# A change to a kernel

A Trainium2 kernel in Tile. Each change is traced through the code before it is run; then its result is given, and at the end why.

## The inputs

From the reference program:

~~~python
D_MODEL = 1024
BATCH = 1
SEQ = 1024
DEPTH = 2
DEC_BATCH = 1
DEC_SEQ = 64
PAST_LEN = 1024
CHUNK = 64
N_EVEN = (DEPTH + 1) // 2
N_ODD = DEPTH // 2
D_POOL = D_MODEL // 2
POOL_WINDOWS = (2, 4, 8, 16)
N_POOL_GROUPS = len(POOL_WINDOWS)
POOL_GROUP = D_POOL // N_POOL_GROUPS
POOL_STATE = max(POOL_WINDOWS) - 1
D_RNN = D_MODEL // 2
N_RNN_BLOCKS = 8
RNN_BLOCK = D_RNN // N_RNN_BLOCKS
CONV_WIDTH = 4
RG_C = 8.0
HEAD_DIM = 64
N_Q_HEADS = D_MODEL // HEAD_DIM
N_KV_HEADS = 4
GROUP = N_Q_HEADS // N_KV_HEADS
WINDOW = 128
N_MEM = 256
N_MEM_HEADS = 4
MEM_HEAD_DIM = D_MODEL // N_MEM_HEADS
D_FF = 4 * D_MODEL
EPS = 1e-6
NEG_INF = -1e30
kernel_name = 'hybrid_stream_pool_rglru_swa_step'
~~~

The reference program's inputs, by name, type and shape:

~~~text
x_prompt: float32 [1, 1024, 1024]
x_sample: float32 [1, 64, 1024]
state_pool: float32 [1, 1, 15, 512]
state_conv: float32 [1, 1, 3, 512]
state_lru: float32 [1, 1, 512]
cache_swa_k: float32 [1, 1, 128, 4, 64]
cache_swa_v: float32 [1, 1, 128, 4, 64]
cache_mem_k: float32 [2, 1, 256, 4, 256]
cache_mem_v: float32 [2, 1, 256, 4, 256]
mem_prompt: float32 [1, 256, 1024]
norm_mix: float32 [2, 1024]
norm_cross: float32 [2, 1024]
norm_mem: float32 [2, 1024]
norm_mlp: float32 [2, 1024]
norm_final: float32 [1024]
w_in_even: float32 [1, 1024, 1536]
conv_w: float32 [1, 4, 512]
conv_b: float32 [1, 512]
w_rg_a: float32 [1, 8, 64, 64]
b_rg_a: float32 [1, 512]
w_rg_x: float32 [1, 8, 64, 64]
b_rg_x: float32 [1, 512]
rg_lambda: float32 [1, 512]
pool_w: float32 [1, 4, 128, 128]
pool_scale: float32 [1, 512]
w_out_even: float32 [1, 1024, 1024]
w_qkv_odd: float32 [1, 1024, 1536]
attn_sinks: float32 [1, 16]
w_o_odd: float32 [1, 1024, 1024]
w_mq: float32 [2, 1024, 1024]
w_mk: float32 [2, 1024, 1024]
w_mv: float32 [2, 1024, 1024]
w_mo: float32 [2, 1024, 1024]
w_up: float32 [2, 1024, 4096]
w_down: float32 [2, 4096, 1024]
~~~

## The kernel

This version passes the check below. Parts that the changes do not touch are left out, as marked.

~~~python
from contextlib import ExitStack
import concourse.bass as bass
import concourse.tile as tile
from concourse import mybir
from concourse.masks import make_identity
F32 = mybir.dt.float32
F32R = mybir.dt.float32r
AF = mybir.ActivationFunctionType
OP = mybir.AluOpType
AX = mybir.AxisListType
D = 1024
KC = D // 128
NT1 = 512
NT2 = 576
T = NT1 + NT2
WIDTH = (NT1, NT2)
# ... lines 17 to 26 left out
U11, U21, U22, T1, T2, T3, T4, U12 = range(8)
S2, S3, S4, S1 = range(4)
SEVEN = [
    ((0, 0), U11, ((0, 0), (0, 1), (1, 0), (1, 1)), "add"),
    ((1, 1), T4, ((1, 0),), "subtract"),
    (S3, T3, ((1, 0), (1, 1)), "add"),
    (S1, T1, ((0, 1), (1, 1)), "add"),
    (S2, T2, ((0, 1), (1, 0), (1, 1)), "add"),
    (S4, U22, ((0, 1),), "add"),
    ((0, 1), U21, ((0, 0),), "add"),
]
TH = T // 2
def body(ctx, tc, I, O):
# ... lines 40 to 44 left out
    def f32(ap):
        return ap.bitcast(F32)
# ... lines 47 to 50 left out
    hpp = ctx.enter_context(tc.tile_pool(name="hpp", bufs=8))
    nrm = ctx.enter_context(tc.tile_pool(name="nrm", bufs=1))
    scr = ctx.enter_context(tc.tile_pool(name="scr", bufs=1, space=bass.MemoryType.DRAM))
# ... lines 54 to 64 left out
    def cols(w, c0, n, k0=0, nk=KC):
        ncols = w.shape[-1]
        return [(slice(0, 128), None, dram(w, k0 * 128 * ncols + c0, [[ncols, 128], [128 * ncols, nk], [1, n]]))]
    def q_cols(w, p, g):
        ncols = w.shape[-1]
        return [(slice(0, 128), h, dram(w, (8 * p + 4 * h + g) * 64, [[ncols, 128], [128 * ncols, KC], [1, 64]]))
                for h in range(2)]
    def o_rows(w, n):
        ncols = w.shape[-1]
        out = []
        for h in range(2):
            for p in range(2):
                src = dram(w, (8 * p + 4 * h) * 64 * ncols + n * 128, [[ncols, 64], [64 * ncols, 4], [1, 128]])
                out.append((slice(64 * h, 64 * h + 64), p, src))
        return out
    plan = []
    for l in range(2):
        for j in range(4):
            for c in range(2):
                plan.append((("mk", l, 2 * j + c), "n", cols(I["w_mk"][l], (2 * j + c) * 128, 128)))
            for i in range(2):
                plan.append((("mv", l, j, i), "d", cols(I["w_mv"][l], j * 256, 256, 4 * i, 4)))
    def plan_dense(w, order, tag):
        for n in order:
            plan.append(((tag, n), "n", cols(w, n * 128, 128)))
    IN_ORDER = [4, 8, 0, 5, 9, 1, 6, 10, 2, 7, 3, 11]
    def plan_cross(l):
        for s in range(2):
            plan_dense(I["w_mq"][l], range(8), ("mq", l, s))
            plan_dense(I["w_mo"][l], range(8), ("mo", l, s))
    def plan_mlp(l):
        stops.append(len(plan))
        w = I["w_down"][l]
        for m, (q, *_) in enumerate(SEVEN):
            for g in range(8):
                if isinstance(q, int):
                    src = sums[l][g][:, q]
                else:
                    src = dram(w, (4 * g + q[1]) * 128 * D + q[0] * 512, [[D, 128], [256 * D, 2], [1, 512]])
                plan.append((("down", l, m, g), "s", [(slice(0, 128), None, src)]))
    stops = []
    sums = [[scr.tile([128, 4, 2, 512], F32, name=f"sums{l}_{g}") for g in range(8)] for l in range(2)]
    plan_dense(I["w_in_even"][0], IN_ORDER, ("in", 0))
    plan_dense(I["w_in_even"][0], IN_ORDER[:3], ("in", 1))
    plan_dense(I["w_out_even"][0], range(8), ("out", 0))
    plan_dense(I["w_in_even"][0], IN_ORDER[3:], ("in", 1))
    plan_dense(I["w_out_even"][0], range(8), ("out", 1))
    plan_cross(0)
    plan_mlp(0)
    for s in range(2):
        plan_dense(I["w_qkv_odd"][0], (8, 9, 10, 11), ("kv", s))
        for pg in range(8):
            plan.append(((("q", s), pg), "q", q_cols(I["w_qkv_odd"][0], pg // 4, pg % 4)))
        for n in range(8):
            plan.append(((("wo", s), n), "o", o_rows(I["w_o_odd"][0], n)))
    plan_cross(1)
    plan_mlp(1)
    class Weights:
        def __init__(self):
            self.loaded, self.split, self.used = 0, 0, 0
# ... lines 125 to 127 left out
        def load(self):
            if self.loaded >= self.stop or self.staged >= self.room:
                return False
            key, kind, pieces = plan[self.loaded]
            self.staged += 1
            st = wst.tile([128, 1024], F32, tag="st", name="st")
            for rows, part, src in pieces:
                if kind == "n":
                    dst = st.rearrange("p (k n) -> p k n", n=128)
                elif kind == "d":
                    dst = st.rearrange("p (k n) -> p k n", n=256)
                elif kind == "s":
                    dst = st.rearrange("p (k n) -> p k n", n=512)
                elif kind == "q":
                    dst = st.rearrange("p (k h n) -> p k h n", h=2, n=64)[:, :, part]
                else:
                    dst = st.rearrange("p (q k n) -> p q k n", q=2, n=128)[rows, part]
                nc.sync.dma_start(dst, src)
            self.stage[self.loaded] = st
            self.loaded += 1
            return True
        def do_split(self):
            st = self.stage.pop(self.split)
            key, kind, pieces = plan[self.split]
# ... lines 152 to 155 left out
            act.activation(wt[:, 0], st, AF.Copy)
            dve.tensor_tensor(wt[:, 1], st, f32(wt[:, 0]), OP.subtract)
            self.tiles[self.split] = wt
            self.staged -= 1
            self.split += 1
        def ahead(self, n=2):
            while self.split < min(self.used + n, self.stop):
                while self.load():
                    pass
                if plan[self.split][1] == "s" and self.more is None:
                    return
                self.do_split()
            while self.load():
                pass
        def resume(self, l, room):
            self.stop, self.room = (stops + [len(plan)])[l + 1], room
        def get(self, key):
            assert plan[self.used][0] == key, (plan[self.used][0], key)
            if self.used not in self.tiles:
                self.ahead()
            wt = self.tiles.pop(self.used)
            self.used += 1
# ... lines 178 to 187 stand in the diff
            small, big = [], []
            for k in ks:
                h, l = rhs(k)
                wh, wl = wt[:, 0, k, c0:c0 + 128], wt[:, 1, k, c0:c0 + 128]
                small += [(wl, h), (wh, l)]
                big.append((wh, h))
            terms += small + big
        product(ps, terms, [])
    def split(h, l, src, on_act=True):
        if on_act:
            act.activation(h, src, AF.Copy)
        else:
            dve.tensor_copy(h, src)
        dve.tensor_tensor(l, src, f32(h), OP.subtract)
    class Pair:
        def __init__(self, whole=True):
            self.h, self.l = [], []
            if whole:
                self.more()
                self.more()
        def more(self):
            self.h.append(hpp.tile([128, 4, NT2], F32R, tag="hp", name="hpH"))
            self.l.append(hpp.tile([128, 4, NT2], F32R, tag="hp", name="hpL"))
        def at(self, c, c0=0, n=None, rows=slice(0, 128)):
            n = NT2 - c0 if n is None else n
            return (self.h[c // 4][rows, c % 4, c0:c0 + n], self.l[c // 4][rows, c % 4, c0:c0 + n])
        def rhs(self, c0, n):
            return lambda k: self.at(k, c0, n)
# ... lines 216 to 225 left out
    x = [[xpool.tile([128, WIDTH[s]], F32, name=f"x{s}_{c}") for c in range(KC)] for s in range(2)]
    class Norm:
        def __init__(self, s, g, pair=True, plain=False):
            self.s, self.g, self.plain = s, g, plain
            self.n = WIDTH[s]
            self.rc = self.rb = None
            self.count = 0
            self.pair = Pair() if pair and not plain else None
            self.out = None if pair else [hpp.tile([128, 4, NT2], F32, tag="hp", name="yT") for _ in range(2)]
            if pair or plain:
                self.ss = nrm.tile([128, NT2], F32, tag="ss", name="ss", bufs=1)
            else:
                self.ss = hpp.tile([128, 4, NT2], F32, tag="hp", name="ssT")[:, 0]
        def chunk(self, c):
            xc, n = x[self.s][c], self.n
            g = gcol[:, c, self.g:self.g + 1]
            if self.plain:
                pass
            elif self.pair is not None:
                h, l = self.pair.at(c, 0, n)
                act.activation(h, xc, AF.Copy, scale=g)
                dve.scalar_tensor_tensor(l, xc, g, f32(h), OP.mult, OP.subtract)
            else:
                act.activation(self.out[c // 4][:, c % 4, :n], xc, AF.Copy, scale=g)
            self.count += 1
            if self.count == 1:
                act.activation(self.ss[:, :n], xc, AF.Square)
            else:
                sq = nrm.tile([128, NT2], F32, tag="sq", name="sq", bufs=1)
                act.activation(sq[:, :n], xc, AF.Square)
                dve.tensor_tensor(self.ss[:, :n], self.ss[:, :n], sq[:, :n], OP.add)
        def columns(self, bank=t_bank):
# ... lines 258 to 265 left out
            self.rc = nrm.tile([128, 8], F32, tag="rc", name="rc", bufs=2)
            rc = self.rc
            for m, b0, b1 in ((128, 0, 4), (64, 4, nb)):
                if b1 > b0:
                    dve.tensor_scalar(rc[:m, b0:b1], ps[:m, b0:b1], 1.0 / D, EPS, op0=OP.mult, op1=OP.add)
                    pool.tensor_tensor(rc[:m, b0:b1], rc[:m, b0:b1], mhalf[:m, b0:b1], OP.pow)
        def rows(self, bank=t_bank):
            if self.rb is not None:
# ... lines 274 to 276 left out
            self.rb = nrm.tile([128, NT2], F32, tag="rb", name="rb", bufs=2)
# ... lines 278 to 280 left out
            act.activation(self.rb[:, :512], ps, AF.Copy)
            if n > 512:
                ps = bank()
                pe.transpose(ps[:, :64], self.rc[:64, 4:5].to_broadcast([64, 128]), ident[:64, :64])
                act.activation(self.rb[:, 512:n], ps[:, :64], AF.Copy)
    def load_vectors(p):
        v1 = p.tile([NCOL, D], F32, name="v1")
        for i, nm in ((G_MEM, "norm_mem"), (G_MIX, "norm_mix"), (G_CROSS, "norm_cross"), (G_MLP, "norm_mlp")):
            pool.dma_start(v1[i:i + 2], I[nm])
        pool.dma_start(v1[G_FIN:G_FIN + 1], I["norm_final"][None, :])
        v2 = p.tile([NV, 512], F32, name="v2")
        for i, ap in ((V_CONVW, I["conv_w"][0]), (V_CONVB, I["conv_b"]), (V_BA, I["b_rg_a"]), (V_BX, I["b_rg_x"]),
                      (V_LAM, I["rg_lambda"]), (V_PSC, I["pool_scale"]), (V_SCONV, I["state_conv"][0, 0]),
                      (V_SLRU, I["state_lru"][0]), (V_SPOOL, I["state_pool"][0, 0])):
            pool.dma_start(v2[i:i + ap.shape[0]], ap)
        raw = p.tile([128, 16], F32, name="sinks")
        pool.dma_start(raw, dram(I["attn_sinks"], 0, [[0, 128], [1, 16]]))
        for h in range(2):
            dve.tensor_copy(sink[64 * h:64 * h + 64, 0], raw[64 * h:64 * h + 64, h::2])
# ... lines 300 to 302 left out
        ps = t_bank()
# ... lines 304 to 306 left out
        ps = t_bank()
# ... lines 308 to 310 left out
    def load_x(s):
        xp = I["x_prompt"][0]
        xs = I["x_sample"][0]
        nat = []
        for b in range(4):
            if b % 2 == 0:
                t = hpp.tile([128, 4, NT2], F32, tag="hp", name="xn").rearrange("p a b -> p (a b)")
            nat.append(t[:, b % 2 * D:b % 2 * D + D])
            pool.dma_start(nat[b], xp[START[s] + 128 * b:START[s] + 128 * b + 128, :])
        if s:
            t = hpp.tile([128, 4, NT2], F32, tag="hp", name="xn").rearrange("p a b -> p (a b)")
            nat.append(t[:, :D])
            pool.dma_start(nat[4][:64], xs)
        yield
        for c in range(KC):
# ... lines 326 to 328 left out
            act.activation(x[s][c][:, :512], ps, AF.Copy)
# ... lines 330 to 333 left out
            yield
    kvd = {}
    def memory_load(p):
        mn = p.tile([128, 2, D], F32, name="memn")
        gm = p.tile([2, D], F32, name="memg")
        nc.sync.dma_start(gm, I["norm_mem"])
        nc.sync.dma_start(mn[:, 0], I["mem_prompt"][0, :128])
        W.load()
        nc.sync.dma_start(mn[:, 1], I["mem_prompt"][0, 128:])
        W.load()
        ps = t_bank()
# ... lines 345 to 349 left out
        for b in range(2):
            for c in range(KC):
                at = 256 * (c % 2) + 128 * b
                pe.transpose(banks[c // 2][:, at:at + 128], mn[:, b, c * 128:(c + 1) * 128], ident)
        return mn, banks, gT
    def factors(p, mn):
        ms = p.tile([128, 2], F32, name="mems")
        junk = hpp.tile([128, 4, NT2], F32, tag="hp", name="junk").rearrange("p a b -> p (a b)")[:, :D]
        for b in range(2):
            act.activation(junk, mn[:, b], AF.Square, accum_out=ms[:, b:b + 1])
        dve.tensor_scalar(ms, ms, 1.0 / D, EPS, op0=OP.mult, op1=OP.add)
        pool.tensor_tensor(ms, ms, mhalf[:, :2], OP.pow)
        rb = p.tile([128, 256], F32, name="memrb")
        ps = mm_bank()
        for b in range(2):
            pe.transpose(ps[:, 128 * b:128 * b + 128], ms[:, b:b + 1].to_broadcast([128, 128]), ident)
        act.activation(rb, ps[:, :256], AF.Copy)
        return ms, rb
    def memory_kv(p, mn, banks, gT):
        mT = p.tile([128, KC, 256], F32, name="memT")
        for l in range(2):
            mh = p.tile([128, KC, 256], F32R, tag="mh", name="mh", bufs=1)
            ml = p.tile([128, KC, 256], F32R, tag="ml", name="ml", bufs=1)
            for c in range(KC):
                g = gT[:, c, l:l + 1]
                src = mT[:, c] if l else banks[c // 2][:, 256 * (c % 2):256 * (c % 2) + 256]
                act.activation(mh[:, c], src, AF.Copy, scale=g)
                dve.scalar_tensor_tensor(ml[:, c], src, g, f32(mh[:, c]), OP.mult, OP.subtract)
                if l == 0 and c % 2:
                    dve.tensor_copy(mT[:, c - 1:c + 1].rearrange("p a b -> p (a b)"), banks[c // 2])
            if l == 0:
                ms, rb = factors(p, mn)
            for j in range(4):
                kT = p.tile([128, 2, 256], F32, tag="kT", name="kT", bufs=2)
                nat = p.tile([128, 2, 256], F32, tag="mnat", name="mnat", bufs=3)
                for c in range(2):
                    wt = W.get(("mk", l, 2 * j + c))
                    ps = mm_bank()
                    dense(ps[:, :256], wt, 0, KC, lambda k: (mh[:, k], ml[:, k]))
                    dve.tensor_tensor(kT[:, c], ps[:, :256], rb, OP.mult)
                    W.ahead()
# ... lines 391 to 395 left out
                act.activation(nat.rearrange("p a b -> p (a b)"), pt, AF.Copy)
                pool.dma_start(O["mem_k_p"][l, 0, :, j, :].rearrange("(m p) d -> p m d", p=128), nat)
                kvd[l, 0, j] = scr.tile([128, 2, 256], F32, name=f"kT{l}_{j}")
# ... lines 399 to 401 left out
                for i in range(2):
                    wt = W.get(("mv", l, j, i))
                    for b in range(2):
                        for k in range(4):
                            h, lo = (t[:, 4 * i + k, b * 128:b * 128 + 128] for t in (mh, ml))
                            terms = ((lo, wt[:, 0, k]), (h, wt[:, 1, k]), (h, wt[:, 0, k]))
# ... lines 408 to 416 left out
    class Mixer:
# ... lines 418 to 472 left out
        def scaled(self, dst, pad, s, b, ps, rb):
            b0, bn = b
            for o, n, q in self.pieces(s):
                lo, hi = max(o, b0), min(o + n, b0 + bn)
                if lo < hi:
                    at = lo + pad * (q + 1)
                    dve.tensor_tensor(dst[:, at:at + hi - lo], ps[:, lo - b0:hi - b0], rb[:, lo:hi], OP.mult)
# ... lines 480 to 485 left out
        def project(self, s, norm):
            rb = None
            for idx, n in enumerate(IN_ORDER):
# ... lines 489 to 494 left out
                if idx == 0:
                    norm.rows()
                    rb = norm.rb
# ... lines 498 to 525 left out
        def rnn_chunk(self, s, c, U, job):
# ... lines 527 to 583 left out
            while job.gate is None:
                yield "wait"
# ... lines 586 to 588 left out
            while not self.open[s]:
                yield "wait"
# ... lines 591 to 596 left out
        def pool_chunk(self, s, g, U):
# ... lines 598 to 609 left out
            for k in range(g + 1):
                nxt = p.tile([128, 606], F32, tag=f"A{k % 2}", name=f"A{k % 2}", bufs=1)
                st = 1 << k
                dve.tensor_tensor(nxt[:, lo + st:L], cur[:, lo + st:L], cur[:, lo:L - st], OP.add)
                cur, lo = nxt, lo + st
                if k % 2:
                    yield
            yield
            d = p.tile([128, NT2], F32, tag="d", name="d", bufs=1)
            win = 2 << g
            for o, n, q in self.pieces(s):
                at = o + 15 * (q + 1)
                dve.scalar_tensor_tensor(d[:, o:o + n], cur[:, at:at + n], 1.0 / win, U[:, at:at + n], OP.mult,
                                         OP.subtract)
            if s == 0:
                dve.tensor_tensor(d[:, :16], cur[:, 15:31], self.invc[:, g], OP.mult)
                dve.tensor_tensor(d[:, :16], d[:, :16], U[:, 15:31], OP.subtract)
# ... lines 627 to 629 left out
            split(dh[:, :n], dl[:, :n], d[:, :n])
            yield
            while not self.open[s]:
                yield "wait"
# ... lines 634 to 636 left out
            for b0, bn in BLOCKS[s]:
                ps = s_bank()
                product(ps[:, :bn], [(pl[:, g], dh[:, b0:b0 + bn]), (ph[:, g], dl[:, b0:b0 + bn])],
                        [(ph[:, g], dh[:, b0:b0 + bn])])
                yh, yl = y.at(g, b0, bn)
                act.activation(yh, ps[:, :bn], AF.Copy, scale=sc)
                dve.scalar_tensor_tensor(yl, ps[:, :bn], sc, f32(yh), OP.mult, OP.subtract)
            yield
        def states(self):
            p = self.p
            for q, suffix in ((0, "p"), (1, "s")):
# ... lines 648 to 651 left out
                act.activation(o, ps[:19], AF.Copy)
# ... lines 653 to 657 left out
    class Queue:
        def __init__(self):
            self.jobs = []
        def add(self, job):
            self.jobs.append(job)
        def step(self, n=1):
            for _ in range(n):
                for job in list(self.jobs):
                    said = next(job.gen, "end")
# ... lines 667 to 671 left out
        def drain(self):
            while self.jobs:
                self.step()
    def project_back(s, key, pair, queue=None, order=None, spare=0, then=None):
        for n in range(8):
            wt = W.get((key, n))
            for b0, bn in BLOCKS[s]:
# ... lines 679 to 681 left out
                dve.tensor_tensor(xs, xs, ps[:, :bn], OP.add)
            W.ahead()
# ... lines 684 to 687 left out
    def cross(l, s, norm, p, then):
# ... lines 689 to 691 left out
        def load_kv(j, which, q):
            if j < 4 and q <= s:
# ... lines 694 to 700 left out
                else:
                    cache = I[("cache_mem_k", "cache_mem_v")[which]]
# ... lines 703 to 709 left out
                split(h, lo, src)
                kvt[j, which, q] = t
        def query(j):
            qh = p.tile([128, 2, NT2], F32R, tag="qh", name="qh", bufs=1)
            ql = p.tile([128, 2, NT2], F32R, tag="ql", name="ql", bufs=1)
            for c in range(2):
                wt = W.get((("mq", l, s), 2 * j + c))
                pss = []
                for b0, bn in BLOCKS[s]:
                    ps = mm_bank()
                    dense(ps[:, :bn], wt, 0, KC, norm.pair.rhs(b0, bn))
                    pss.append((b0, bn, ps))
                if j == 0 and c == 0:
                    norm.rows()
                W.ahead()
                for b0, bn, ps in pss:
                    q32 = p.tile([128, 512], F32, tag="q32", name="q32", bufs=1)
                    dve.scalar_tensor_tensor(q32[:, :bn], ps[:, :bn], 1.0 / 16.0, norm.rb[:, b0:b0 + bn], OP.mult,
                                             OP.mult)
                    split(qh[:, c, b0:b0 + bn], ql[:, c, b0:b0 + bn], q32[:, :bn])
                if c == 0:
                    yield
            st["q", j] = (qh, ql)
        groups = [(0, [(0, 128), (128, 128)]), (0, [(256, 128), (384, 128)])]
        if s:
            groups.append((1, [(512, 64)]))
        def scores(j):
            qh, ql = st["q", j]
            ps_of = []
            for q, bl in groups:
                kv = kvt[j, 0, q]
                ps = s_bank()
                for i, (t0, m) in enumerate(bl):
                    small, big = [], []
                    for c in range(2):
                        a, b = qh[:, c, t0:t0 + m], ql[:, c, t0:t0 + m]
                        small += [(b, kv[:, 0, c]), (a, kv[:, 1, c])]
                        big.append((a, kv[:, 0, c]))
                    product(ps[:m, i * 256:(i + 1) * 256], small, big)
# ... lines 749 to 759 left out
                ps_of.append(pr)
            st["p", j] = ps_of
        def flip(j):
            prs = st.pop(("p", j))
            t = p.tile([128, 2, 2, NT2], F32R, tag="tp", name="tp", bufs=1)
            for m in range(2):
# ... lines 766 to 768 left out
                split(t[:, 0, m, :512], t[:, 1, m, :512], pt)
            if s:
# ... lines 771 to 773 left out
                split(t[:, 0, :, 512:], t[:, 1, :, 512:], pt[:, :128].rearrange("p (m t) -> p m t", m=2))
            st["t", j] = t
        def values(j):
# ... lines 777 to 780 left out
            for c in range(2):
                kv = kvt[j, 1, 0]
                ps = mm_bank()
                small, big = [], []
                for k in range(2):
                    vh, vl = (kv[:, i, k, c * 128:(c + 1) * 128] for i in range(2))
                    a, b = (t[:, i, k, :512] for i in range(2))
                    small += [(vl, a), (vh, b)]
                    big.append((vh, a))
                product(ps, small, big)
                oh, ol = o.at(2 * j + c, 0, 512)
                split(oh, ol, ps)
            if s:
                kv = kvt[j, 1, 1]
                ps = mm_bank()
                for c in range(2):
                    at = 128 * c
                    terms = []
                    for k in range(2):
                        vh, vl = (kv[:, i, k, c * 128:(c + 1) * 128] for i in range(2))
                        terms += [(ps[:, at:at + 128].rearrange("p (i t) -> p i t", i=2), vh, t[:, :, k, 512:]),
                                  (ps[:, at + 64:at + 128], vl, t[:, 0, k, 512:])]
                    for i, (dst, a, b) in enumerate(terms):
                        pe.matmul(dst, a, b, start=i == 0, stop=i == len(terms) - 1)
                o32 = p.tile([128, 2, 2, 64], F32, tag="o32", name="o32", bufs=1)
                act.activation(o32.rearrange("p c i t -> p (c i t)"), ps[:, :256], AF.Copy)
                pool.tensor_tensor(o32[:, :, 0], o32[:, :, 0], o32[:, :, 1], OP.add)
                for c in range(2):
                    oh, ol = o.at(2 * j + c, 512, 64)
                    split(oh, ol, o32[:, c, 0])
        for which, q in ((0, 0), (0, 1), (1, 0), (1, 1)):
            load_kv(0, which, q)
        for j in range(4):
            q = query(j)
            next(q)
            if j:
                load_kv(j, 1, 0)
                flip(j - 1)
            next(q, None)
            load_kv(j + 1, 0, 0)
            if j:
                values(j - 1)
# ... lines 823 to 845 stand in the diff
        t = hpp.tile([128, 4, NT2], F32R, tag="hp", name="uhl").rearrange("p a b -> p (a b)")
        h, lo = (t[:, 2 * TH * i:2 * TH * i + 2 * TH] for i in range(2))
        split(h, lo, ur.rearrange("p a b -> p (a b)"))
        return t[:, :4 * TH].rearrange("p (i k t) -> p i k t", i=2, k=2)
    def operands(s, g, nm, raw, ops, alloc):
        h = WIDTH[s] // 2
        def scaled(dst, k0, t):
# ... lines 853 to 892 stand in the diff
                if r == 2:
                    order = [1, 2, 6, 5, 4, 3, 7]
                elif r + 1 == len(self.rounds):
                    order = [1, 6, 5, 2, 4, 7, 3]
                self.slots += [(r, m) for m in order]
            first, last = {}, {}
            for i, (r, m) in enumerate(self.slots):
                w = 7 * self.rounds[r][0] + STREAM.index(WT[m])
                first.setdefault(w, i)
# ... lines 902 to 908 stand in the diff
            self.wp, self.st = [], {}
        def load(self, k, odd):
            if k < len(self.streams):
                st = wst.tile([128, 1024], F32, tag="st", name="st")
                w, n = I["w_up"][self.l], 2 * self.streams[k] + odd
                nc.sync.dma_start(st.rearrange("p (k n) -> p k n", n=128), cols(w, n * 128, 128)[0][2])
                self.st[k, odd] = st
        def weights(self, w):
            k, j = divmod(w, 7)
            name = STREAM[j]
            even, odd = self.st[k, 0], self.st[k, 1]
            lo, hi = slice(0, 512), slice(512, 1024)
            src = {"A22": odd[:, hi], "A11": even[:, lo], "S2": even[:, lo], "S1": odd[:, hi], "A12": even[:, hi],
                   "S3": odd[:, lo], "S4": even[:, hi]}[name]
            if len(self.wp) == j:
                if j % 2 == 0:
                    self.pair = wpp.tile([128, 2, 1024], F32R, tag="wp", name="wp") if j < 6 else self.one
                self.wp.append(self.pair[:, :, 512 * (j % 2):512 * (j % 2) + 512])
            split(self.wp[j][:, 0], self.wp[j][:, 1], src)
            if name == "A11":
                pool.tensor_tensor(odd[:, hi], odd[:, lo], odd[:, hi], OP.add)
                pool.tensor_tensor(odd[:, lo], even[:, lo], odd[:, lo], OP.subtract)
                pool.tensor_tensor(even[:, lo], odd[:, hi], even[:, lo], OP.subtract)
            elif name == "A12":
                pool.tensor_tensor(even[:, hi], even[:, hi], even[:, lo], OP.subtract)
            elif name == "S3":
                self.load(k + 1, 0)
                if k + 1 == len(self.streams):
                    W.resume(self.l, 2)
                    W.ahead()
            elif name == "S4":
                self.load(k + 2, 1)
                if k + 1 == len(self.streams):
                    W.resume(self.l, 3)
                    W.ahead()
        def first(self, n):
            if n == 5:
                self.load(0, 1)
                self.load(0, 0)
                self.load(1, 1)
            if n >= 5:
                for i in [i for i in sorted(self.at) if i <= 0]:
                    while self.at[i] and (self.at[i][0] // 2 <= n - 5 or n == 7):
                        self.weights(self.at[i].pop(0))
        def run(self, ops, bufs, us, hook):
            banks, cs, done = {}, {}, set()
            def add(to, a, b, op=OP.add):
                dve.tensor_tensor(to, b, a, op)
            flow = [("p1", (1,), lambda u, m: act.activation(u[:, 1], m[1], AF.Copy)),
                    ("c11", (2, "p1"), lambda u, m: add(u[:, 0], u[:, 1], m[2])),
                    ("u2", (6, "p1"), lambda u, m: add(u[:, 3], u[:, 1], m[6])),
                    ("u3", (7, "u2", "c11"), lambda u, m: add(u[:, 1], u[:, 3], m[7])),
                    ("c22", (5, "u3"), lambda u, m: add(u[:, 2], u[:, 1], m[5])),
                    ("u4", (5, "u3"), lambda u, m: add(u[:, 3], u[:, 3], m[5])),
                    ("c21", (4, "c22"), lambda u, m: dve.tensor_tensor(u[:, 1], u[:, 1], m[4], OP.subtract)),
                    ("c12", (3, "u4"), lambda u, m: add(u[:, 3], u[:, 3], m[3])),
                    ("end", ("c11", "c22", "c21", "c12"), None)]
            def finish(r):
                k, s = self.rounds[r]
                n, q = WIDTH[s] // 2, self.streams[k]
                u = cs.pop(r)[:, :, :n]
                if not sums_of_u:
                    sums_of_u.extend(nrm.tile([128, NT2], F32, tag=tag, name=tag, bufs=1) for tag in ("ss", "sq"))
                t = [a[:, n * i:n * i + n] for a in sums_of_u for i in range(2)]
                act.activation(u, u, AF.Relu)
# ... lines 974 to 986 stand in the diff
                hook(i)
                k, s = self.rounds[r]
                n = WIDTH[s] // 2
                cs.setdefault(r, bufs[r % 3])
# ... lines 991 to 996 stand in the diff
                small, big = [], []
                for c in range(4):
# ... lines 999 to 1005 stand in the diff
                        if make is None:
                            finish(r)
                        else:
                            make(cs[r][:, :, :n], {t: banks[r, t] for t in takes if isinstance(t, int)})
            for todo in store:
                nc.sync.dma_start(*todo)
    def mlp(l, back, nm, last):
        g = G_MLP + l
        up = Up(l)
        us = [scr.tile([128, 7, 2, TH], F32, name=f"u{l}_{i}") for i in range(8)]
        def wide(name, dtype=F32):
            return hpp.tile([128, 4, NT2], dtype, tag="hp", name=name).rearrange("p a b -> p (a b)")
        def raws(s):
            h = WIDTH[s] // 2
            pairs = [t[:, :8 * h].rearrange("p (i c t) -> p i c t", i=2, c=4) for t in map(wide, ("rc", "ra", "rb"))]
            raw = {b: pairs[i // 2][:, i % 2] for i, b in enumerate(("T1", "T2", "B11", "B12", "B22", "B21"))}
            raw["T4"] = raw["B11"]
            return raw
        def operand(b):
            return wide(b, F32R).rearrange("p (i k t) -> p i k t", i=2, k=4)
        with phase(f"mlp{l}") as outer:
            up.one = outer.tile([128, 2, 512], F32R, name="wp7")
            one = outer.tile([128, 1152], F32, name="uC2")
            held = ExitStack()
            p = held.enter_context(phase(f"up{l}"))
            ops = [{b: p.tile([128, 2, 4, 256], F32R, name=f"{b}_{l}") for b in BT.values()}, {}]
            raw = raws(0)
            raw["T3"] = wide("rd")[:, :1024].rearrange("p (c t) -> p c t", c=4)
            make = operands(0, g, nm, raw, ops[0], None)
            def then(n):
                for _ in range(2):
                    next(make, None)
                up.first(n)
            project_back(**back, then=then)
            for _ in make:
                pass
            nm1 = Norm(1, g, plain=True)
            for c in range(KC):
                nm1.chunk(c)
            raw1 = raws(1)
            raw1["T3"] = one.rearrange("p (c t) -> p c t", c=4)
            for b in ("B11", "T2", "T1", "B21"):
                ops[1][b] = operand(b)
            two = wide("uC")
            bufs = [two[:, :1152], two[:, 1152:], one]
# ... lines 1051 to 1077 stand in the diff
    def mlp_down(l, us, ready, last, p):
        steps = [(m, h) for m in range(7) for h in range(2)]
        banks = {}
        def evacuate(m, s, c):
            to, sign = SEVEN[m][2:]
            h = WIDTH[s] // 2
            ps = banks.pop((s, c))
            for half in range(2):
                ts = [t for hh, t in to if hh == half]
                xs = x[s][c + 4 * half]
                if len(ts) == 2:
                    xs = xs.rearrange("p (a t) -> p a t", a=2)
                    dve.tensor_tensor(xs, xs, ps[:, :h].unsqueeze(1).to_broadcast([128, 2, h]), getattr(OP, sign))
                elif ts:
                    xs = xs[:, h * ts[0]:h * ts[0] + h]
                    dve.tensor_tensor(xs, xs, ps[:, :h], getattr(OP, sign))
        for i, (m, half) in enumerate(steps):
            after = steps[i + 1] if i + 1 < len(steps) else None
            end = after is None
            wts = [W.get(("down", l, m, 4 * half + g)) for g in range(4)]
            uts = [ready.pop((m, 4 * half + g)) for g in range(4)]
            for s in range(2):
                n, c0 = WIDTH[s] // 2, 256 * s
                if end:
                    finish = last(s)
                    next(finish)
                for c in range(4):
# ... lines 1105 to 1107 left out
                    for g in range(4):
                        for k in range(2):
                            wh, wl = (wts[g][:, j, k, 128 * c:128 * c + 128] for j in range(2))
                            uh, ul = (uts[g][:, j, k, c0:c0 + n] for j in range(2))
                            first = half == 0 and g == 0 and k == 0
                            pe.matmul(ps, wl, uh, start=first, stop=False)
# ... lines 1114 to 1117 left out
                    if after is not None and s == 0:
                        W.ahead(c + 1)
                        g = 4 * after[1] + c
                        ready[after[0], g] = load_u(us, p, after[0], g)
                    if end:
                        next(finish, None)
    class Window:
        def __init__(self, p):
            self.p = p
            self.k = [[p.tile([128, 128 + NT2], F32R, name=f"k{i}_{a}") for i in range(2)] for a in range(2)]
# ... lines 1128 to 1136 left out
        def put(self, b, src, rows=slice(0, 128), which=slice(0, 2)):
            at = slice(0, 3, 2) if which == slice(0, 2) else slice(2 * which.start, 2 * which.start + 1)
            h, l = (self.block(b)[rows, part].rearrange("p i (a d) -> p i a d", d=64)[:, :, at] for part in range(2))
            split(h, l, src[rows, :, which])
        def caches(self):
            p = self.p
            ck, cv = I["cache_swa_k"][0, 0], I["cache_swa_v"][0, 0]
# ... lines 1144 to 1151 left out
            self.put(9, v4, which=slice(0, 1))
# ... lines 1153 to 1156 left out
            self.put(10, v4, slice(0, 64), slice(1, 2))
            self.put(9, v4, slice(64, 128), slice(1, 2))
# ... lines 1159 to 1161 left out
            split(self.ck[0].rearrange("p a b -> p (a b)"), self.ck[1].rearrange("p a b -> p (a b)"), pt[:, :256])
        def project(self, s, norm):
            p = self.p
            n = WIDTH[s]
            rb = None
# ... lines 1167 to 1172 left out
            for i in range(4):
                wt = W.get((("kv", s), 8 + i))
                pss = []
                for b0, bn in BLOCKS[s]:
                    ps = mm_bank()
                    dense(ps[:, :bn], wt, 0, KC, norm.pair.rhs(b0, bn))
                    pss.append((b0, bn, ps))
                if i == 0:
                    norm.rows()
                    rb = norm.rb
                W.ahead()
                wide = p.tile([128, 64 + NT2], F32, tag="r", name="kv32", bufs=2)
                r = wide[:, 64:]
                for b0, bn, ps in pss:
                    dve.tensor_tensor(r[:, b0:b0 + bn], ps[:, :bn], rb[:, b0:b0 + bn], OP.mult)
                if i < 2:
                    split(self.k[i][0][:, t0:t0 + n], self.k[i][1][:, t0:t0 + n], r[:, :n])
                else:
                    dve.memset(wide[:, :64], 0.0)
                    vt.append(wide)
# ... lines 1193 to 1199 left out
            for b in range(5):
# ... lines 1201 to 1210 left out
                if last:
                    self.put(4 * s + 4, src, slice(0, 64), slice(1, 2))
                    if s:
                        self.put(10, src, slice(0, 64), slice(0, 1))
                        self.put(10, src, slice(64, 128), slice(1, 2))
                elif b == 0 and s:
                    self.put(4, src, which=slice(0, 1))
                    self.put(4, src, slice(64, 128), slice(1, 2))
# ... lines 1219 to 1222 left out
            for pg in range(8):
                wt = W.get((("q", s), pg))
                for b0, bn in (((0, 512),), ((0, 320), (320, 256)))[s]:
# ... lines 1226 to 1228 left out
                    dve.scalar_tensor_tensor(q32[:, :bn], ps[:, :bn], 0.125, rb[:, b0:b0 + bn], OP.mult, OP.mult)
                    h, lo = (self.queries(a, pg // 4)[:, b0 // 64:(b0 + bn) // 64, pg % 4] for a in (self.q.h, self.q.l))
                    split(h, lo, q32[:, :bn].rearrange("p (n t) -> p n t", t=64))
                W.ahead()
# ... lines 1233 to 1237 left out
        def store(self, ps, nm):
            p = self.p
            nat = p.tile([128, 256], F32, tag="nat", name="nat", bufs=1)
            act.activation(nat, ps[:, :256], AF.Copy)
            pool.dma_start(O[nm + "_p"][0, 0].rearrange("m k d -> m (k d)"), nat)
            nat = p.tile([128, 256], F32, tag="nat", name="nat", bufs=1)
            act.activation(nat[:64], ps[:64, 256:512], AF.Copy)
# ... lines 1245 to 1257 left out
        def scores(self, j):
            n, i = j["n"], j["i"]
            blk = n - 8 * (n >= 8)
            j["s"] = [s_bank()[:, :384].rearrange("p (g m) -> p g m", g=2) for _ in range(2)]
            for sv, a, (lo, hi) in zip(j["s"], self.turns(n), self.valid(n)):
                rows = slice(64 * a, 64 * a + 64)
                if n == 16:
                    keys = [(0, 128, *(t[rows, i] for t in self.ck)), (128, 64, *(t[rows, 640:] for t in self.k[i]))]
                else:
                    k0 = 64 * blk if n >= 8 else max(0, 64 * n - 128)
                    keys = [(lo, hi - lo, *(t[rows, k0:k0 + hi - lo] for t in self.k[i]))]
                for gp in range(2):
                    qh, ql = (self.queries(t, i)[rows, blk, 2 * gp:2 * gp + 2] for t in (self.q.h, self.q.l))
                    for c0, m, kh, kl in keys:
                        product(sv[:, gp, c0:c0 + m], [(ql, kh), (qh, kl)], [(qh, kh)])
        def maxima(self, j):
            n, i, p = j["n"], j["i"], self.p
            mx, es = (p.tile([128, 4], F32, tag=nm, name=nm, bufs=3) for nm in ("mx", "es"))
            cs = slice(4 * i, 4 * i + 4)
            for f, (lo, hi) in enumerate(self.valid(n)):
                dve.tensor_reduce(mx[:, 2 * f:2 * f + 2], j["s"][f][:, :, lo:hi], axis=AX.X, op=OP.max, negate=True)
            dve.tensor_tensor(mx, mx, nsink[:, n % 2, cs], OP.min)
            dve.tensor_tensor(es, mx, sink[:, n % 2, cs], OP.add)
            j["mx"], j["es"] = mx, es
        def exponentials(self, j):
# ... lines 1283 to 1285 left out
            for f, (lo, hi) in enumerate(self.valid(n)):
                if n == 1:
                    act.activation(pr[:, :, 192 * f:192 * f + 64], j["s"][f][:, :, lo:lo + 64], AF.Copy, scale=0.0)
# ... lines 1289 to 1319 left out
        def spread(self, j):
# ... lines 1321 to 1328 left out
            for f, a in enumerate(self.turns(n)):
                if blocks[2 + f] is not None:
                    rows = slice(64 * f, 64 * f + 64)
# ... lines 1332 to 1341 left out
        def values(self, j):
# ... lines 1343 to 1345 left out
            def add(vh, vl, ts):
# ... lines 1347 to 1350 left out
            for f, a in enumerate(self.turns(n)):
                if n:
                    v, cs = self.block(blocks[f]), slice(64 * a, 64 * a + 128)
# ... lines 1354 to 1371 left out
        def step(self, t):
            def at(k):
# ... lines 1374 to 1406 left out
    def phase(name):
        return tc.tile_pool(name=name, bufs=1, reuse_waits="tile")
# ... lines 1409 to 1430 left out
    def main():
# ... lines 1432 to 1443 left out
        with phase("mixer") as p:
            q = Queue()
            mx = Mixer(p, q)
            first = mx.project(0, norm)
# ... lines 1448 to 1527 left out
~~~

## The check

Each version is built for the chip and then run in the instruction-level simulator with its race detector on. The run must end, and the outputs must be finite and agree with the reference within bounds. A version can fail by a data race, a semaphore race, a deadlock, NaN or inf, wrong values, a read of memory that it has not written, or a refusal by the build. The simulator fills memory that was never written with NaN and refuses most reads of bytes that still belong to an earlier tile. Tile gives a tile its slot at its first write; tiles of one tag take their slots in the order in which the code first writes them, while other ready work may be reordered; a deadlock over slots is found when the kernel is built.

## Change 1, to the kernel above

~~~diff
--- before.py
+++ after.py
@@ -178,10 +178,12 @@
             n = {"d": 256, "s": 512}.get(plan[self.used - 1][1], 128)
             return wt.rearrange("p a (k n) -> p a k n", n=n)
     W = Weights()
-    def product(ps, small, big):
+    def product(ps, small, big, in_order=False):
         terms = small + big
         for i, (a, b) in enumerate(terms):
-            pe.matmul(ps, a, b, start=i == 0, stop=i == len(terms) - 1)
+            m = pe.matmul(ps, a, b, start=i == 0, stop=i == len(terms) - 1)
+            if in_order:
+                tc.keep_in_program_order(m)
     def dense(ps, wt, c0, nk, rhs, order=None):
         terms = []
         for ks in order or [range(nk)]:
@@ -823,23 +825,10 @@
                 load_kv(j, 1, 1)
             scores(j)
             load_kv(j + 1, 0, 1)
-            for q in range(2):
-                weights_sums(l, 8 * s + 2 * j + q, p)
         flip(3)
         values(3)
         then()
         return dict(s=s, key=("mo", l, s), pair=o, order=[range(6), range(6, 8)], spare=4 - 2 * s)
-    def weights_sums(l, q, p):
-        a = p.tile([128, 4, 512], F32, tag="quarters", name="quarters", bufs=1)
-        for i in range(2):
-            nc.sync.dma_start(a[:, 2 * i:2 * i + 2],
-                              I["w_down"][l][256 * q + 128 * i:256 * q + 128 * i + 128]
-                              .rearrange("p (h n) -> p h n", h=2))
-        pool.tensor_tensor(a[:, 3], a[:, 1], a[:, 3], OP.add)
-        pool.tensor_tensor(a[:, 1], a[:, 0], a[:, 1], OP.subtract)
-        pool.tensor_tensor(a[:, 0], a[:, 3], a[:, 0], OP.subtract)
-        pool.tensor_tensor(a[:, 2], a[:, 2], a[:, 0], OP.subtract)
-        nc.sync.dma_start(sums[l][q // 2][:, :, q % 2], a)
     def load_u(us, p, m, g):
         ur = p.tile([128, 2, TH], F32, tag="ur", name="ur", bufs=3)
         nc.sync.dma_start(ur, us[g][:, SEVEN[m][1]])
@@ -853,40 +842,46 @@
             for c in range(4):
                 dve.scalar_tensor_tensor(dst[:, c], x[s][k0 + c][:, t * h:t * h + h], gcol[:, k0 + c, g:g + 1],
                                          nm.rb[:, t * h:t * h + h], OP.mult, OP.mult)
-        def parts(b):
+        def parts(b, engine=dve):
             if b not in ops:
                 ops[b] = alloc(b)
-            split(ops[b][:, 0], ops[b][:, 1], raw[b])
+            act.activation(ops[b][:, 0], raw[b], AF.Copy)
+            engine.tensor_tensor(ops[b][:, 1], raw[b], f32(ops[b][:, 0]), OP.subtract)
         scaled(raw["B11"], 0, 0)
+        yield
+        parts("B11")
+        yield
+        scaled(raw["B21"], 4, 0)
+        yield
+        parts("B21")
         yield
         scaled(raw["B12"], 0, 1)
         yield
         dve.tensor_tensor(raw["T1"], raw["B12"], raw["B11"], OP.subtract)
-        parts("B11")
         yield
         scaled(raw["B22"], 4, 1)
         yield
-        scaled(raw["B21"], 4, 0)
+        dve.tensor_tensor(raw["T2"], raw["B22"], raw["T1"], OP.subtract)
+        pool.tensor_tensor(raw["T3"], raw["B22"], raw["B12"], OP.subtract)
         yield
-        pool.tensor_tensor(raw["T3"], raw["B22"], raw["B12"], OP.subtract)
-        dve.tensor_tensor(raw["T2"], raw["B22"], raw["T1"], OP.subtract)
         parts("T2")
         yield
+        parts("T1")
+        yield
         dve.tensor_tensor(raw["T4"], raw["T2"], raw["B21"], OP.subtract)
-        for b in ("B21", "T1", "T4", "B22", "T3"):
-            parts(b)
-            yield
+        yield
+        parts("T4")
+        yield
+        parts("B22", pool)
+        parts("T3", pool)
     WT = dict(zip((1, 2, 3, 4, 5, 6, 7), ("A11", "A12", "S4", "A22", "S1", "S2", "S3")))
     BT = dict(zip((1, 2, 3, 4, 5, 6, 7), ("B11", "B21", "B22", "T4", "T1", "T2", "T3")))
     STREAM = ["A22", "A11", "S2", "S1", "A12", "S3", "S4"]
     class Up:
         def __init__(self, l):
             self.l = l
-            self.streams = [0, 1, 0] + list(range(2, 16)) + [14]
-            self.rounds = [(0, 0), (1, 0), (1, 1), (2, 1)]
-            for k in range(3, 17):
-                self.rounds += [(k, 0), (k, 1)] if self.streams[k] != 14 else [(k, 0)]
-            self.rounds.append((17, 1))
+            self.streams = list(range(16)) + [0]
+            self.rounds = [(0, 0)] + [(k, s) for k in range(1, 16) for s in range(2)] + [(16, 1)]
             self.slots = []
             for r, (k, s) in enumerate(self.rounds):
                 order = [4, 1, 2, 6, 7, 5, 3]
@@ -902,7 +897,7 @@
                 last[w] = i
             self.at, before, count = {}, -9, 7 * len(self.streams)
             for w in range(count):
-                wanted = min(first[v] for v in range(w, min(w + 7, count))) - 5
+                wanted = min(first[v] for v in range(w, min(w + 7, count))) - 9
                 before = max(before, last.get(w - 7, -9) + 1, wanted)
                 assert before <= first[w], (w, before, first[w])
                 self.at.setdefault(before, []).append(w)
@@ -974,13 +969,35 @@
                 act.activation(u, u, AF.Square)
                 pool.tensor_tensor(t[0], u[:, 3], u[:, 0], OP.subtract)
                 pool.tensor_tensor(t[2], u[:, 2], u[:, 3], OP.subtract)
-                pool.tensor_tensor(t[1], u[:, 2], t[0], OP.subtract)
-                pool.tensor_tensor(t[3], t[1], u[:, 1], OP.subtract)
+                dve.tensor_tensor(t[1], u[:, 2], t[0], OP.subtract)
+                dve.tensor_tensor(t[3], t[1], u[:, 1], OP.subtract)
                 to = us[q // 2][:, :, q % 2, 256 * s:256 * s + n]
                 store.append((to[:, U11:U22 + 1], u[:, :3]))
                 for j, a in enumerate(sums_of_u):
                     store.append((to[:, T1 + 2 * j:T1 + 2 * j + 2], a[:, :2 * n].rearrange("p (i t) -> p i t", i=2)))
             store, sums_of_u = [], []
+            quarters = []
+            def weights_sums(i):
+                piece, turn = divmod(i, 6)
+                if i < 0 or piece >= 32:
+                    return
+                q, at = piece // 2, slice(256 * (piece % 2), 256 * (piece % 2) + 256)
+                if not quarters:
+                    quarters.extend(nrm.tile([128, NT2], F32, tag="rb", name="quarters", bufs=2)[:, :512]
+                                    .rearrange("p (h n) -> p h n", h=2) for _ in range(2))
+                (a11, a12), (a21, a22) = ((t[:, 0], t[:, 1]) for t in quarters)
+                if turn == 0:
+                    for j, t in enumerate(quarters):
+                        rows = I["w_down"][self.l][256 * q + 128 * j:256 * q + 128 * j + 128]
+                        nc.sync.dma_start(t, rows.rearrange("p (h n) -> p h n", h=2)[:, :, at])
+                elif turn == 3:
+                    pool.tensor_tensor(a22, a21, a22, OP.add)
+                    pool.tensor_tensor(a21, a11, a21, OP.subtract)
+                    pool.tensor_tensor(a11, a22, a11, OP.subtract)
+                    pool.tensor_tensor(a12, a12, a11, OP.subtract)
+                elif turn == 5:
+                    for j, t in enumerate(quarters):
+                        nc.sync.dma_start(sums[self.l][q // 2][:, j:4:2, q % 2, at], t)
             for i, (r, m) in enumerate(self.slots):
                 for w in self.at.get(i, []):
                     self.weights(w)
@@ -991,6 +1008,7 @@
                 if i % 7 == 4:
                     while store:
                         nc.sync.dma_start(*store.pop(0))
+                weights_sums(i - 24)
                 ps = {1: mm_bank, 2: mm_bank, 4: t_bank}.get(m, s_bank)()[:, :n]
                 banks[r, m] = ps
                 wt, b = self.wp[STREAM.index(WT[m])], ops[s][BT[m]]
@@ -999,7 +1017,7 @@
                     wh, wl = (wt[:, part, 128 * c:128 * c + 128] for part in range(2))
                     small += [(wl, b[:, 0, c]), (wh, b[:, 1, c])]
                     big.append((wh, b[:, 0, c]))
-                product(ps, small, big)
+                product(ps, small, big, i == 0)
                 for name, takes, make in flow:
                     if (r, name) not in done and all((r, t) in (banks if isinstance(t, int) else done) for t in takes):
                         done.add((r, name))
@@ -1051,27 +1069,26 @@
             bufs = [t.rearrange("p (i t) -> p i t", i=4) for t in bufs]
             engines = {mybir.EngineType.SP, mybir.EngineType.Pool, mybir.EngineType.PE}
             ready, pools = {}, {}
+            make1 = operands(1, g, nm1, raw1, ops[1], operand)
             def hook(i):
-                r, m = up.slots[i]
+                r, n = divmod(i, 7)
                 if i == 3:
                     nm1.columns()
                 elif i == 5:
                     nm1.rows()
-                    for _ in operands(1, g, nm1, raw1, ops[1], operand):
-                        pass
-                if r + 1 == len(up.rounds) and i % 7 == 0:
+                if 5 <= i < 24:
+                    next(make1, None)
+                if r + 2 == len(up.rounds) and n == 0:
                     held.close()
                     pools["down"] = held.enter_context(phase(f"down{l}"))
                     W.more = pools["down"]
-                if r + 1 == len(up.rounds) and 1 <= i % 7 <= 4:
-                    n = len(ready)
-                    ready[0, n] = load_u(us, pools["down"], 0, n)
+                if r + 1 == len(up.rounds) and n:
+                    W.ahead(min(n, 4))
+                    if n < 5:
+                        ready[0, n - 1] = load_u(us, pools["down"], 0, n - 1)
             with tc.manual_schedule(engines=engines):
                 up.run(ops, bufs, us, hook)
             p = pools["down"]
-            while len(ready) < 4:
-                n = len(ready)
-                ready[0, n] = load_u(us, p, 0, n)
             mlp_down(l, us, ready, last, p)
             W.more = None
             held.close()
~~~

### Trace

1. The hunks in order.
- `product` gains `in_order`, which passes each matmul to `tc.keep_in_program_order`.
- `cross` loses `weights_sums` (tag "quarters", `sums[l]` stores).
- `operands` gets a new step order, and the low halves of B22 and T3 move to `pool`.
- `Up` gets `streams` = 0..15 then 0, and 32 rounds.
- The weight lead goes from 5 to 9 slots.
- `finish` moves two subtractions from `pool` to `dve`.
- `run` gains `weights_sums(i - 24)` on two tiles of nrm tag "rb".
- The first product of `run` is in order.
- `mlp` spreads `make1` over slots 5 to 23 and opens the down pool a round earlier.

2. `product`. `dense` passes three arguments, so `in_order` is False there; only slot 0 sets it. It adds an order among PE matmuls, which the Trainium skill says already start and complete in program order. Nothing changes in start flags or banks. The builder call itself has no printed body.

3. Rounds. r=0 is (0,0), r=1 is (1,0), r=2 is (1,1), r=29 is (15,0), r=30 is (15,1), r=31 is (16,1). With seven slots each there are 224 slots, 0 to 223. Stream 0 serves s=0 at r=0 and s=1 at r=31; streams 1 to 15 serve both. Every (stream, s) pair occurs once. `held.close()` runs at r+2 == 32, so at i=210. `ops[0]` is last used at r=29, slots 203 to 209. No s=0 operand is read after the close.

4. Lead of 9. `before` is still at least `last.get(w-7)+1`, so a `wp` place is rewritten only after its last product in the code. For r=0, values at or below zero are taken by `first(n)`, which runs for n=5, 6 and 7 before `run`. That closes.

5. `operands`, counted by `next`. Call 1 scales B11; 2 splits it; 3 scales B21; 4 splits it; 5 scales B12; 6 makes T1; 7 scales B22; 8 makes T2 and T3; 9 splits T2; 10 splits T1; 11 makes T4; 12 splits T4; 13 splits B22 and T3. For s=0, `then` gives up to two calls on each of eight trips and `for _ in make` drains the rest, so `ops[0]` is complete before `run`.

6. For s=1, call k falls at i = k + 4, since `if 5 <= i < 24: next(make1, None)`. Call 1 comes just after `nm1.rows()` at i=5. Round 2 occupies slots 14 to 20 with order [1, 2, 6, 5, 4, 3, 7]. B11 is split at i=6 and used at 14; B21 at 8, used at 15; T2 at 13, used at 16; T1 at 14, used at 17; T4 at 16, used at 18; B22 and T3 at 17, used at 19 and 20. The hook runs before the product, so each split operand exists under its name.

7. Slots of tag "hp" for s=1. Three raw pairs, four named operands and `uC` fill all 8. T4's operand is first written in call 12, after raw T1/T2 was last read in call 11. B22's follows the last read of raw B11/B12 (T4) in call 12. T3's follows the split of B22. Each waits only on earlier code, so no cycle appears.

8. Do the raw buffers survive the longer span? `raw1["T3"] = one.rearrange("p (c t) -> p c t", c=4)` covers all 1152 columns of `uC2`. The same tile is `bufs[2]`, and `cs.setdefault(r, bufs[r % 3])` gives it to r=2. Raw T3 is written by `pool` at i=12 and read by `parts("T3", pool)` at i=17.

9. Between them comes slot 14, (r=2, m=1). After its product, flow "p1" takes bank 1 at once: `act.activation(u[:, 1], m[1], AF.Copy)` with n=288 writes columns 288:576 of `one`. At slot 15 "c11" writes 0:288. At slot 16 "u2" writes 864:1152. Then at i=17 both instructions of `parts("T3", pool)` read `one`. Three of four chunks of T3 are partial products of stream 1. Before the change all of `operands` ran at i=5, before slot 14. Dependency tracking orders the accesses as traced: no race, but the overwritten value is kept. Every S3·T3 product for s=1 uses it, through "u3" into c22, c21 and c12.

10. `weights_sums` indices. The old code put row block i, column half h at `a[:, 2*i+h]` and computed S1 = a1 + a3, S3 = a0 - a1, S2 = S1 - a0, S4 = a2 - S2. So a1 is rows 0, columns 1, and a2 is rows 1, columns 0. In the new code `quarters[j]` holds row block j, with the column half as its middle index, so `a12` is old a1 and `a21` is old a2.

11. Does the new arithmetic match? `a22 = a21 + a22` is old a2 + a3, where a1 + a3 is required. `a21 = a11 - a21` is a0 - a2, where a0 - a1 is required. `a12 - a11` starts from a1, where a2 is required. The stores `j:4:2` put t0 at indices 0 and 2 (S2, S4) and t1 at 1 and 3 (S3, S1), so the slots agree with the names while the off-diagonal blocks are exchanged. `plan_mlp` reads `(0, 1)` as column half 0, odd row block, paired with U21; that is old a2 and fixes the convention. All four sums in `sums[l]` are therefore wrong for the unchanged U operands.

12. Lifetime of `quarters`. They are first written at i=24, taking both "rb" slots; `nm.rb` was last used before `run` and `nm1.rb` at i=11. Piece 31 starts at i=210 and is stored at i=215, inside 223. All 32 pieces are written. Plan entries with m=2, the first to read `sums`, come after 16 directly read ones. No unwritten read is seen.

13. `finish`. `t[1]` on `dve` follows `t[0]` on `pool`; both are SBUF tiles with tracked dependencies. Operands on `pool` here are never PSUM: raw, `ops`, `u` and `quarters` all lie in SBUF. That closes.

14. Last round. `load_u` runs at n=1 to 4, giving `ready[0, 0..3]`, which is what `mlp_down` pops first. `W.more` is set at i=210, before the `W.ahead` calls of r=31. The depths inside the left-out lines are not settled, but no cycle is visible.

15. Weighing. Two faults are certain on every schedule: raw T3 overwritten in `one` before its split, and the exchanged off-diagonal blocks in `weights_sums`. Both produce finite numbers through ordered accesses. Each feeds the MLP of both layers, far beyond rounding. The forecast is that the run ends and the comparison fails on values.

Verdict before the run: it gives wrong values (chance of passing: 3 in 100).

### Result

The version produced NaN or inf.

~~~text
NonfiniteError: u0_0_6221 has 36864 nan elements, 26.47058823529412%
~~~

## Trying a fix

`load_u` reads `us[g][:, SEVEN[m][1]]`, 128 × 2 × 544 = 139264 elements; the 36864 NaN ones are 128 × 288, 26.47 %: one stream's s=1 columns. `u0_0` is `us[0]`, streams 0 and 1. The new `self.streams = list(range(16)) + [0]` leaves stream 0, s=1, to round 31. The hook at slot 218 loads `us[0]`, but round 31 finishes at slot 223 and is stored after the loop. The deferred stream has to lie in 8 to 15, loaded only inside `mlp_down`; deferring 15 keeps the early loads. Comparison would next meet two value faults: step 9's overwritten raw T3, cured by keeping round 2 off `one`, and steps 10 and 11's exchanged blocks, cured by names and store indices that follow the row blocks.

~~~diff
--- before.py
+++ after.py
@@ -881,5 +881,5 @@
         def __init__(self, l):
             self.l = l
-            self.streams = list(range(16)) + [0]
+            self.streams = [15] + list(range(15)) + [15]
             self.rounds = [(0, 0)] + [(k, s) for k in range(1, 16) for s in range(2)] + [(16, 1)]
             self.slots = []
@@ -986,5 +986,5 @@
                     quarters.extend(nrm.tile([128, NT2], F32, tag="rb", name="quarters", bufs=2)[:, :512]
                                     .rearrange("p (h n) -> p h n", h=2) for _ in range(2))
-                (a11, a12), (a21, a22) = ((t[:, 0], t[:, 1]) for t in quarters)
+                (a11, a21), (a12, a22) = ((t[:, 0], t[:, 1]) for t in quarters)
                 if turn == 0:
                     for j, t in enumerate(quarters):
@@ -998,5 +998,5 @@
                 elif turn == 5:
                     for j, t in enumerate(quarters):
-                        nc.sync.dma_start(sums[self.l][q // 2][:, j:4:2, q % 2, at], t)
+                        nc.sync.dma_start(sums[self.l][q // 2][:, 2 * j:2 * j + 2, q % 2, at], t)
             for i, (r, m) in enumerate(self.slots):
                 for w in self.at.get(i, []):
@@ -1005,5 +1005,5 @@
                 k, s = self.rounds[r]
                 n = WIDTH[s] // 2
-                cs.setdefault(r, bufs[r % 3])
+                cs.setdefault(r, bufs[(r - 2 * (r > 1)) % 3])
                 if i % 7 == 4:
                     while store:
~~~

Round 31 now fills `us[7]`, read only after the final stores. Round 2 takes `bufs[0]`, whose round 0 store is issued at slot 11; round 3 takes `bufs[1]`, stored at slot 18; `one` waits for round 4, after T3's split at slot 17. The tiles now hold S2, S3 and S4, S1, matching indices 0 to 3. Tile counts stay unchanged. The remaining risk is a fault in left-out lines or later phases that the NaN stop hid. Chance of passing: 84 in 100.

The patched version passed the check.

The run confirms that the unwritten read is gone and that the outputs agree; the patched version was not run on a chip. The patch cures the fault. No run tested the `bufs` and `quarters` hunks alone. Rounds 2 and 3 now wait for the stores of rounds 0 and 1. "Has to lie in 8 to 15" holds only while the `load_u` calls stay where they are.

## Why change 1 failed

The deciding rule comes from the code: the load stands before the store, so a tracked dependency can only make the store wait for the load. Before the change the last round was stream 14, also in `us[7]`, so the loads of that round read buffers already stored. A chip would be harmed too, since the load would fetch whatever DRAM held; not run.

The trace in hindsight. Step 14 missed the fault. It says `load_u` gives `ready[0, 0..3]`, "which is what `mlp_down` pops first", and asks only whether the key exists, not who had written `us[0]`. Step 3 had already set down that r=31 is (16,1), stream 0. Joining that with `us[q // 2]` in `finish` shows the unwritten read. Step 12 looked for unwritten reads in `sums` only.

Step 9 errs in a detail: "u3" writes `u[:, 1]`, which feeds c22 and c21. c12 is built in `u[:, 3]` by "u4" and takes nothing from m=7.

The two faults of steps 9 and 11 follow from the printed code, though no run shows them alone; the patched version has neither. Step 15 ranked them first, but both give finite numbers and would show at the output comparison, after the layer-0 load has met NaN. Its forecast that the run ends and the comparison fails on values was therefore false.

To carry over. When a change moves the stores to a DRAM buffer or the loads from it, compare the slot of each early load with the slot of the last store to that same buffer and columns, the final round above all.
